# A change to a kernel

A Trainium2 kernel in Tile. Each change is traced through the code before it is run; then its result is given, and at the end why.

## The inputs

From the reference program:

~~~python
D_MODEL = 1024
BATCH = 1
SEQ = 128
DEPTH = 2
DEC_BATCH = 1
DEC_SEQ = 256
PAST_LEN = 128
GRID_W = 64
CONV_DIM = 512
CONV_K = 3
NA_HEADS = 8
NA_HD = 64
NA_WIN_R = 8
NA_WIN_C = 16
MLA_HEADS = 8
MLA_NOPE = 64
MLA_ROPE = 32
MLA_V = 64
Q_LORA = 256
KV_LORA = 128
FFN_DIM = 2816
N_BRANCH = 3
N_MOD = 9
ROPE_BASE = 10000.0
EPS = 1e-6
Q_BLOCK = 128
NEG_INF = -1e30
MLA_SCALE = (MLA_NOPE + MLA_ROPE) ** -0.5
NA_SCALE = NA_HD ** -0.5
IN_SPLITS = (CONV_DIM, CONV_DIM, CONV_DIM,
             NA_HEADS * NA_HD, NA_HEADS * NA_HD, NA_HEADS * NA_HD,
             Q_LORA, KV_LORA, MLA_ROPE,
             D_MODEL, D_MODEL, D_MODEL)
IN_DIM = 3 * CONV_DIM + 3 * NA_HEADS * NA_HD + Q_LORA + KV_LORA + MLA_ROPE + N_BRANCH * D_MODEL
kernel_name = "hybrid_diffusion_conv_na_mla_step"
~~~

The reference program's inputs, by name, type and shape:

~~~text
x_prompt: float32 [1, 128, 1024]
x_sample: float32 [1, 256, 1024]
cache_na_k: float32 [1, 2, 8, 128, 64]
cache_na_v: float32 [1, 2, 8, 128, 64]
cache_mla_ckv: float32 [1, 2, 128, 128]
cache_mla_krope: float32 [1, 2, 128, 32]
c: float32 [1, 1024]
c_ctx: float32 [1024]
w_ada: float32 [2, 1024, 9216]
b_ada: float32 [2, 9216]
norm_g: float32 [2, 3, 1024]
w_ffn1_gate: float32 [2, 1024, 2816]
w_ffn1_up: float32 [2, 1024, 2816]
w_ffn1_down: float32 [2, 2816, 1024]
w_ffn2_gate: float32 [2, 1024, 2816]
w_ffn2_up: float32 [2, 1024, 2816]
w_ffn2_down: float32 [2, 2816, 1024]
w_in: float32 [2, 1024, 6560]
conv_w: float32 [2, 3, 512]
conv_b: float32 [2, 512]
na_rpb: float32 [2, 8, 15, 31]
mla_qnorm: float32 [2, 256]
w_uq: float32 [2, 256, 768]
mla_kvnorm: float32 [2, 128]
w_ukv: float32 [2, 128, 1024]
w_conv_out: float32 [2, 512, 1024]
w_na_out: float32 [2, 512, 1024]
w_mla_out: float32 [2, 512, 1024]
w_o: float32 [2, 1024, 1024]
final_g: float32 [1024]
~~~

## The kernel

This version passes the check below.

~~~python
from contextlib import ExitStack
import numpy as np
import concourse.bass as bass
import concourse.tile as tile
from concourse import mybir
from concourse._compat import with_exitstack
F32 = mybir.dt.float32
F32R = mybir.dt.float32r
BF16 = mybir.dt.bfloat16
I32 = mybir.dt.int32
AF = mybir.ActivationFunctionType
ALU = mybir.AluOpType
AX = mybir.AxisListType
PSUM = bass.MemoryType.PSUM
P = 128
L = 2
D = 1024
KD = 8
F = 2816
KF = 22
NCTX = 128
NLAT = 256
TOK = NCTX + NLAT
PAST = 128
ALLK = TOK + PAST
GRID_W = 64
WIN_R, WIN_C = 8, 16
NMOD = 9
EPS = 1e-6
NA_SCALE = 0.125
MLA_SCALE = float(96 ** -0.5)
STREAMS = ((0, slice(0, NCTX)), (1, slice(NCTX, TOK)))
BPC = 8
RAW = 3
RAWA = 2
AHEAD = 3
SBUFS = AHEAD + 1
GROUP = 6
STEPS = {2: (0, 1, 0, 2, 1, 0), 3: (3, 2, 1, 4, 3, 2), 4: (5, 4, 3, 6, 5, 4), 5: (7, 6, 5, 7), 6: (6,), 7: (7,)}
START_STEPS = {4: (0, 1, 0, 2, 1, 0), 5: (3, 2, 1, 4, 3, 2), 6: (5, 4, 3, 6, 5, 4), 7: (7, 6, 5, 7, 6, 7)}
START = {0: 0, 1: 1, 3: 2, 5: 3}
O_B, O_C, O_X = 0, 512, 1024
O_Q, O_K, O_V = 1536, 2048, 2560
O_CQ, O_CKV, O_KR = 3072, 3328, 3456
O_G = 3488
SWAP = [8 + i if i < 8 else i - 8 for i in range(16)] + [24 + i if i < 8 else 8 + i for i in range(16)]
def plan():
    items = [("ahead", 1)]
    def blk(name, l, k, cols):
        items.append(("d", name, l, k * P, cols))
    def tile_of(name, l, kt, c0):
        for k in range(kt):
            blk(name, l, k, slice(c0, c0 + P))
    def place(name=None):
        items.append(("place", name))
    def ffn(l, n):
        g, u, dn = (f"w_ffn{1 + n // 2}_{x}" for x in ("gate", "up", "down"))
        start = (l, n) == (0, 0)
        for k in range(KD):
            if start and k in START:
                items.extend(("s", 0, m, START[k], i) for m in (1, 0) for i in range(2))
            for f in range(GROUP // 2):
                blk(g, l, k, slice(f * P, f * P + P))
                blk(u, l, k, slice(f * P, f * P + P))
        if start:
            items.append(("ahead", AHEAD))
        for f in range(GROUP // 2, KF):
            for k in range(KD):
                for name in (g, u):
                    blk(name, l, k, slice(f * P, f * P + P))
                if f > GROUP // 2 and k % 4 == 3:
                    place((l, n, "up"))
        for m in range(KD):
            for half in range(2):
                for k in range(half * KF // 2, (half + 1) * KF // 2):
                    blk(dn, l, k, slice(m * P, m * P + P))
                if m < KD - 1:
                    place()
    def mixers(l):
        kr = [O_KR + i for i in range(32)] + [O_KR + i for i in SWAP]
        for k in range(KD):
            for cols in (slice(O_CQ, O_CQ + P), slice(O_CQ + P, O_CKV), slice(O_CKV, O_KR), kr + kr,
                         slice(O_Q, O_Q + P), slice(O_Q + P, O_Q + 2 * P)):
                blk("w_in", l, k, cols)
        for base in (O_Q, O_K):
            for j in range(2 if base == O_Q else 0, 4):
                tile_of("w_in", l, KD, base + j * P)
        for j in range(4):
            blk("w_ukv", l, 0, [2 * j * 128 + 64 + x for x in range(64)]
                + [(2 * j + 1) * 128 + 64 + x for x in range(64)])
        conv = iter([(j, o) for j in range(4) for o in (O_C, O_X, O_B)])
        def query(h):
            q = [h * 96 + 64 + x for x in range(32)] + [h * 96 + 64 + x for x in SWAP]
            nope = [h * 96 + x for x in range(64)]
            for k in range(2):
                blk("w_uq", l, k, nope + q if h % 2 else q + nope)
            if h % 2 == 0:
                blk("w_ukv", l, 0, [(h + 1) * 128 + x for x in range(64)] + [h * 128 + x for x in range(64)])
        query(0)
        query(1)
        for i in (*range(8), *range(8, 18, 2)):
            if i + 2 < 8:
                query(i + 2)
            if i == 8:
                for k in range(KD):
                    for j in range(4):
                        blk("w_in", l, k, slice(O_V + j * P, O_V + j * P + P))
            for _ in range(FILL[i]):
                j, o = next(conv)
                tile_of("w_in", l, KD, o + j * P)
        for m in range(KD):
            for b in range(3):
                tile_of("w_in", l, KD, O_G + b * D + m * P)
                place()
            for name in ("w_conv_out", "w_na_out", "w_mla_out"):
                tile_of(name, l, 4, m * P)
            place()
        for m in range(KD):
            tile_of("w_o", l, KD, m * P)
    for l in range(L):
        ffn(l, 0)
        mixers(l)
        ffn(l, 2)
    return items
FILL = {0: 1, 1: 1, 2: 1, 3: 0, 4: 1, 5: 0, 6: 1, 7: 0, 8: 0, 10: 2, 12: 2, 14: 2, 16: 1}
def modulations():
    at = [x[1] for x in plan() if x[0] == "place"]
    up = max(i for i, x in enumerate(at) if x == (0, 0, "up"))
    first = [(0, 2), (0, 4), (0, 3)]
    rest = [(0, m) for m in (5, 7, 6, 8)] + [(1, m) for m in (1, 0, 2, 4, 3, 5, 7, 6, 8)]
    out = {}
    for vectors, lo, hi in ((first, 2, up), (rest, up + 1, int(len(at) * SPREAD))):
        tiles = [("a", *v, t) for v in vectors for t in range(KD)]
        for i, x in enumerate(tiles):
            out.setdefault(lo + i * (hi - lo) // len(tiles), []).append(x)
    return out
SPREAD = 0.8
ADA = modulations()
def chunks():
    items = plan()
    dense = [x for x in items if x[0] == "d"]
    dense += [dense[-1]] * (-len(dense) % BPC)
    order, n, done, ahead, places = [], 0, 0, 0, 0
    for x in items:
        if x[0] == "ahead":
            ahead = x[1]
        elif x[0] == "s":
            order.append(x)
        elif x[0] == "place":
            order.extend(ADA.get(places, []))
            places += 1
        else:
            while done * BPC < min((n // BPC + ahead + 1) * BPC, len(dense)):
                order.append(("d", dense[done * BPC:(done + 1) * BPC]))
                done += 1
            n += 1
    return order
def pack(inputs):
    order = chunks()
    out = np.empty((len(order), P, BPC * P), np.float32)
    for i, c in enumerate(order):
        if c[0] == "a":
            at = c[2] * D + c[3] * P
            out[i] = inputs["w_ada"][c[1], :, at:at + P].T
        elif c[0] == "s":
            at = c[2] * D + c[3] * 2 * P
            w = inputs["w_ada"][c[1], c[4] * D // 2:(c[4] + 1) * D // 2, at:at + 2 * P]
            out[i].reshape(P, 4, 2 * P)[:] = w.reshape(4, P, 2 * P).transpose(1, 0, 2)
        else:
            for b, (_, name, l, r, cols) in enumerate(c[1]):
                out[i, :, b * P:(b + 1) * P] = inputs[name][l][r:r + P, cols]
    return out
C_ID, C_ONE, C_CSE, C_CSO, C_CSK, C_PM, C_MASK, C_END = 0, 128, 256, 640, 1024, 1408, 1536, 1600
def constants():
    cst = np.zeros((P, C_END), np.float32)
    cst[:, C_ID:C_ID + P] = np.eye(P)
    cst[:, C_ONE:C_ONE + P] = 1.0
    inv = (1.0 / (np.float32(10000.0) ** (np.arange(8, dtype=np.float32) / np.float32(8)))).astype(np.float32)
    t = np.arange(NLAT)
    cos, sin = np.empty((32, NLAT), np.float32), np.empty((32, NLAT), np.float32)
    for half, pos in enumerate((t // GRID_W, t % GRID_W)):
        ang = pos.astype(np.float32)[None, :] * inv[:, None]
        for part, sign in ((0, -1.0), (1, 1.0)):
            r = half * 16 + part * 8
            cos[r:r + 8] = np.cos(ang)
            sin[r:r + 8] = sign * np.sin(ang)
    rope = np.zeros((64, TOK), np.float32)
    rope[:32, :NCTX] = 1.0
    rope[:32, NCTX:] = cos
    rope[32:, NCTX:] = sin
    cst[:, C_CSE:C_CSO] = np.concatenate([rope, np.ones((64, TOK), np.float32)])
    cst[:, C_CSO:C_CSK] = np.concatenate([np.ones((64, TOK), np.float32), rope])
    cst[:64, C_CSK:C_PM] = rope
    cst[:64, C_PM:C_MASK] = (np.arange(64)[:, None] % 32 == np.arange(P)[None, :] % 32)
    col = np.arange(GRID_W)
    start = np.clip(col - WIN_C // 2, 0, GRID_W - WIN_C)
    rel = col[None, :] - start[:, None]
    mask = np.where((rel >= 0) & (rel < WIN_C), 0.0, -1e30).astype(np.float32)
    cst[:, C_MASK:] = np.concatenate([mask, mask])
    return cst
V_C, V_BADA, V_NG, V_FG, V_CW, V_CB, V_QN, V_KN, V_END = 0, 16, 160, 208, 216, 240, 248, 252, 254
def vectors(x):
    def cols(a):
        return np.asarray(a).reshape(-1, P).T
    v = np.empty((P, V_END), np.float32)
    v[:, V_C:V_BADA:2] = cols(x["c_ctx"])
    v[:, V_C + 1:V_BADA:2] = cols(x["c"])
    v[:, V_BADA:V_NG] = cols(x["b_ada"])
    v[:, V_NG:V_FG] = cols(x["norm_g"])
    v[:, V_FG:V_CW] = cols(x["final_g"])
    v[:, V_CW:V_CB] = cols(x["conv_w"])
    v[:, V_CB:V_QN] = cols(x["conv_b"])
    v[:, V_QN:V_KN] = cols(x["mla_qnorm"])
    v[:, V_KN:] = cols(x["mla_kvnorm"])
    return v
class Ring:
    def __init__(self, order, size):
        self.order, self.size = order, size
        self.at = self.used = 0
class Weights:
    def __init__(self, nc, pool, src):
        self.nc, self.pool, self.src = nc, pool, src
        self.order = chunks()
        self.tiles = {}
        self.rings = {"raw": Ring([i for i, c in enumerate(self.order) if c[0] != "a"], RAW),
                      "rawa": Ring([i for i, c in enumerate(self.order) if c[0] == "a"], RAWA)}
        self.dense = [i for i, c in enumerate(self.order) if c[0] == "d"]
        self.adas = iter([i for i, c in enumerate(self.order) if c[0] in "as"])
        self.parts = {}
        self.split_at = 0
        self.n = 0
        self.ahead = 1
    def pump(self, tag, upto=None):
        ring = self.rings[tag]
        while ring.at < (upto or len(ring.order)):
            i = ring.order[ring.at]
            if self.order[i][0] == "s":
                self.tiles[i] = self.start.pop(0)
            elif ring.used < ring.size:
                self.tiles[i] = self.pool.tile([P, BPC * P], F32, tag=tag, bufs=ring.size, name=tag)
                ring.used += 1
            else:
                break
            self.nc.sync.dma_start(out=self.tiles[i], in_=self.src[i])
            ring.at += 1
    def release(self, i):
        tag = "rawa" if self.order[i][0] == "a" else "raw"
        del self.tiles[i]
        self.rings[tag].used -= 1
        self.pump(tag)
    def split(self, upto):
        nc = self.nc
        while self.split_at <= min(upto, len(self.dense) - 1):
            i = self.dense[self.split_at]
            raw = self.tiles[i]
            hi = self.pool.tile([P, BPC * P], F32R, tag="hi", bufs=SBUFS, name="hi")
            lo = self.pool.tile([P, BPC * P], F32R, tag="lo", bufs=SBUFS, name="lo")
            nc.scalar.copy(hi, raw)
            nc.vector.tensor_tensor(lo, raw, hi.bitcast(F32), op=ALU.subtract)
            self.parts[self.split_at] = (hi, lo)
            self.release(i)
            self.split_at += 1
    def prepare(self):
        self.split(self.n // BPC + self.ahead)
    def next(self, n=1):
        u, b = divmod(self.n, BPC)
        if b == 0:
            self.split(u + self.ahead)
            self.parts.pop(u - 1, None)
        assert b + n <= BPC
        self.n += n
        return tuple(x[:, b * P:(b + n) * P] for x in self.parts[u])
    def ada(self):
        i = next(self.adas)
        return i, self.order[i], self.tiles[i]
@with_exitstack
def step_kernel(ctx, tc, xT, cc, wst, cst_d, vec_d, rpb, ck_na, cv_na, ck_kv, ck_r, yd, o_k, o_v, o_ckv, o_kr):
    nc = tc.nc
    ctx.enter_context(tc.manual_schedule())
    base = ctx.enter_context(tc.tile_pool(name="base", bufs=1))
    psum = ctx.enter_context(tc.tile_pool(name="psum", bufs=8, space=PSUM))
    def ps():
        return psum.tile([P, 512], F32, tag="ps", name="ps")
    def wt(n=TOK):
        return base.tile([P, TOK], F32, tag="w", bufs=8, name="w")[:, :n]
    def small(n, dtype=F32):
        return base.tile([P, 16], dtype, tag="small", bufs=16, name="small")[:, :n]
    def mm3(out, w, x, start, stop):
        nc.tensor.matmul(out, w[0], x[0], start=start, stop=False)
        nc.tensor.matmul(out, w[0], x[1], start=False, stop=False)
        nc.tensor.matmul(out, w[1], x[0], start=False, stop=stop)
    def split(hi, lo, full):
        nc.scalar.copy(hi, full)
        nc.vector.tensor_tensor(lo, full, hi.bitcast(F32), op=ALU.subtract)
    cb = base.tile([P, 2, D], F32, name="cb")
    X = base.tile([P, KD, TOK], F32, name="X")
    vec = base.tile([P, V_END], F32, name="vec")
    cst = base.tile([P, C_END], F32, name="cst")
    nc.sync.dma_start(out=vec, in_=vec_d)
    nc.sync.dma_start(out=cst[:, :C_CSE], in_=cst_d[:, :C_CSE])
    ident = cst[:, C_ID:C_ID + P]
    ones = cst[:, C_ONE:C_ONE + P]
    W = Weights(nc, base, wst)
    up = base.tile([P, TOK + 4], F32, name="up")
    nc.gpsimd.memset(up, 0.0)
    mods = [base.tile([P, NMOD, KD, 2], F32, name=f"mod{l}") for l in range(L)]
    hh = base.tile([P, KD, TOK + 2], F32R, name="hh")
    hl = base.tile([P, KD, TOK + 2], F32R, name="hl")
    def add_bias(l, m, t, n):
        b = vec[:, V_BADA + (l * NMOD + m) * KD + t:][:, :n]
        mod = mods[l][:, m, t:t + n, :]
        nc.vector.tensor_tensor(mod, mod, b.unsqueeze(2).to_broadcast([P, n, 2]), op=ALU.add)
    def start_quarter(m, c, cz):
        acc = ps()
        for half in range(2):
            i, what, raw = W.ada()
            assert what == ("s", 0, m, c, half), (what, m, c, half)
            w = raw.rearrange("p (k n) -> p k n", k=4)
            for j in range(4):
                nc.tensor.matmul(acc[32 * j:32 * j + 32, 0:2 * P], cz[:, 4 * half + j, :], w[:, j, :],
                                 start=half == 0, stop=half == 1)
        t = wt(2 * P)
        nc.vector.tensor_copy(t, acc[:, 0:2 * P])
        def finish():
            tp = ps()
            for i in range(2):
                nc.tensor.transpose(tp[:, i * P:(i + 1) * P], t[:, i * P:(i + 1) * P], ident)
            nc.vector.tensor_reduce(mods[0][:, m, 2 * c:2 * c + 2, :],
                                    tp[:, 0:2 * P].rearrange("p (i j v) -> p i v j", i=2, j=4)[:, :, 0:2, :],
                                    axis=AX.X, op=ALU.add)
            add_bias(0, m, 2 * c, 2)
        return finish
    place = iter(range(10000))
    def ada():
        for _, l, m, t in ADA.get(next(place), []):
            i, what, w = W.ada()
            assert what == ("a", l, m, t), (what, l, m, t)
            for v in range(2):
                junk = base.tile([P, D], BF16, tag="junk", name="junk")
                nc.vector.scalar_tensor_tensor(junk, w, 1.0, cb[:, v], op0=ALU.mult, op1=ALU.mult,
                                               accum_out=mods[l][:, m, t, v:v + 1])
            W.release(i)
            if t == KD - 1:
                add_bias(l, m, 0, KD)
    def newton(v, y, a):
        nc.vector.tensor_scalar(a.bitcast(I32), v.bitcast(I32), 1, None, op0=ALU.logical_shift_right)
        nc.vector.tensor_scalar(y.bitcast(I32), a.bitcast(I32), -1, 0x5F3759DF, op0=ALU.mult, op1=ALU.add)
        for _ in range(3):
            nc.vector.tensor_tensor(a, y, y, op=ALU.mult)
            nc.vector.scalar_tensor_tensor(a, a, -0.5, v, op0=ALU.mult, op1=ALU.mult)
            nc.vector.scalar_tensor_tensor(y, a, 1.5, y, op0=ALU.add, op1=ALU.mult)
    def rsqrt(v, n):
        y = small(n)
        newton(v, y, small(n))
        return y
    def inverse_rms():
        ss = ps()
        for n, sq in enumerate(sums):
            nc.tensor.matmul(ss[:, :TOK], ones_r, sq, start=n == 0, stop=n == 1)
        v, a = wt(), wt()
        rb = base.tile([P, TOK], F32, tag="rb", name="rb")
        nc.vector.tensor_scalar(v, ss[:, :TOK], 1.0 / D, EPS, op0=ALU.mult, op1=ALU.add)
        newton(v, rb, a)
        return rb
    def rms_sums(parts):
        ss = ps()
        for j, (squares, _) in enumerate(parts):
            for i in range(3):
                for n, sq in enumerate(squares):
                    nc.tensor.matmul(ss[:, 3 * j + i:3 * j + i + 1], sq[:, i * P:(i + 1) * P], ones[:, 0:1],
                                     start=n == 0, stop=n == len(squares) - 1)
        n = 3 * len(parts)
        v = small(n)
        for j, (_, count) in enumerate(parts):
            nc.vector.tensor_scalar(v[:, 3 * j:3 * j + 3], ss[:, 3 * j:3 * j + 3], 1.0 / count, EPS,
                                    op0=ALU.mult, op1=ALU.add)
        y = rsqrt(v, n)
        return [y[:, 3 * j:3 * j + 3] for j in range(len(parts))]
    def everywhere(y):
        rb = ps()
        for i in range(3):
            nc.tensor.matmul(rb[:, i * P:(i + 1) * P], y[:, i:i + 1].to_broadcast([P, P]), ident, start=True, stop=True)
        return rb[:, :TOK]
    sumsq, sums = [], []
    ones_r = base.tile([P, P], F32R, name="ones_r")
    nc.scalar.copy(ones_r, ones)
    def split_squares():
        sums[:] = [base.tile([P, TOK], F32R, tag=x, name=x) for x in ("sqh", "sql")]
        split(sums[0], sums[1], sumsq[0])
    def add_square(t, last=False):
        if t == 0:
            sumsq[:] = [base.tile([P, TOK], F32, tag="acc", bufs=1, name="acc")]
            nc.scalar.activation(sumsq[0], X[:, 0, :], AF.Square)
        else:
            q = wt()
            nc.scalar.activation(q, X[:, t, :], AF.Square)
            if last:
                sumsq.append(q)
            else:
                nc.vector.tensor_tensor(sumsq[0], sumsq[0], q, op=ALU.add)
    A = {}
    def scales(l, idx, ts=slice(0, KD)):
        if ts.start == 0:
            A[0] = base.tile([P, KD, 2], F32, tag="A", bufs=2, name="A")
        m, g = mods[l], vec[:, V_NG + (l * 3 + idx) * KD:][:, ts]
        nc.vector.scalar_tensor_tensor(
            A[0][:, ts], m[:, 3 * idx + 1, ts], 1.0, g.unsqueeze(2).to_broadcast([P, ts.stop - ts.start, 2]),
            op0=ALU.add, op1=ALU.mult)
        b = m[:, 3 * idx, ts]
        nc.vector.tensor_copy(hh[:, ts, TOK:], b)
        nc.vector.tensor_tensor(hl[:, ts, TOK:], b, hh[:, ts, TOK:].bitcast(F32), op=ALU.subtract)
    def scaled(t):
        for s, sl in STREAMS:
            nc.scalar.activation(hh[:, t, sl], X[:, t, sl], AF.Copy, scale=A[0][:, t, s:s + 1])
        for s, sl in STREAMS:
            nc.vector.scalar_tensor_tensor(hl[:, t, sl], X[:, t, sl], A[0][:, t, s:s + 1],
                                           hh[:, t, sl].bitcast(F32), op0=ALU.mult, op1=ALU.subtract)
    def norm_tile(l, idx, t, rb):
        h = wt()
        nc.vector.tensor_tensor(h, X[:, t, :], rb, op=ALU.mult)
        yield
        for s, sl in STREAMS:
            nc.scalar.activation(h[:, sl], h[:, sl], AF.Identity, bias=mods[l][:, 3 * idx, t, s:s + 1],
                                 scale=A[0][:, t, s:s + 1])
        yield
        split(hh[:, t, :TOK], hl[:, t, :TOK], h)
        yield
    def first_group(l, idx, pool=None):
        steps = START_STEPS if pool else STEPS
        at_rms = 3 if pool else 1
        if pool:
            cz = pool.tile([P, KD, 32], F32, name="cz")
            nc.vector.memset(cz, 0.0)
            nc.scalar.activation(cz[:, :, 0:2], vec[:, V_C:V_BADA].rearrange("p (k v) -> p k v", v=2), AF.Silu)
        rest = {}
        def start(c):
            for finish in rest.pop(c):
                finish()
            scales(0, 0, slice(2 * c, 2 * c + 2))
            if c == 0:
                W.split(0)
            for t in (2 * c, 2 * c + 1):
                scaled(t)
            if c < 2:
                add_square(2 * c)
                add_square(2 * c + 1)
        out = [ps() for _ in range(GROUP)]
        for k in range(KD):
            if pool and k in START:
                rest[START[k]] = [start_quarter(m, START[k], cz) for m in (1, 0)]
                if k == 0:
                    start(0)
            for j, o in enumerate(out):
                if pool and k % 2 and k < KD - 1 and j == 2:
                    W.prepare()
                    start(k // 2 + 1)
                mm3(o[:, :TOK + 2], W.next(), (hh[:, k, :], hl[:, k, :]), k == 0, k == KD - 1)
            if pool and k == 2:
                for t in range(4, KD):
                    add_square(t)
                split_squares()
            if k == at_rms:
                rb = inverse_rms()
                tiles = [norm_tile(l, idx, t, rb) for t in range(KD)]
            for t in steps.get(k, ()):
                next(tiles[t])
        b = small(2 * GROUP)
        for j, o in enumerate(out):
            nc.vector.tensor_copy(b[:, 2 * j:2 * j + 2], o[:, TOK:TOK + 2])
        return out, rb, b
    def kt(h, k):
        return h[0][:, k, :TOK], h[1][:, k, :TOK]
    def dense_tile(h, n=KD, halfway=None):
        out = ps()
        for k in range(n):
            if halfway and k == n // 2:
                halfway()
            mm3(out[:, :TOK], W.next(), kt(h, k), k == 0, k == n - 1)
        return out
    def update(l, idx, half, following):
        g = base.tile([P, KD, 2], F32, tag="G", bufs=2, name="G")
        nc.vector.tensor_scalar(g, mods[l][:, 3 * idx + 2], half, None, op0=ALU.mult)
        def one(t, out):
            for s, sl in STREAMS:
                nc.vector.scalar_tensor_tensor(X[:, t, sl], out[:, sl], g[:, t, s:s + 1], X[:, t, sl],
                                               op0=ALU.mult, op1=ALU.add)
            W.prepare()
            add_square(t, not following and t == KD - 1)
            if following:
                scaled(t)
                if t == KD - 1:
                    split_squares()
            else:
                nc.scalar.activation(X[:, t, :], X[:, t, :], AF.Copy, scale=vec[:, V_FG + t:V_FG + t + 1])
        if following:
            scales(*following)
        return one
    def ffn(l, idx):
        h = hh, hl
        start = (l, idx) == (0, 0)
        if start:
            with tc.tile_pool(name="start", bufs=1, reuse_waits="tile") as pool:
                W.start = [pool.tile([P, BPC * P], F32, name=f"s{i}") for i in range(16)]
                for t, upto in ((0, 5), (2, 10), (4, 12), (6, 16)):
                    W.pump("raw", upto)
                    nc.sync.dma_start(out=X[:, t:t + 2, :], in_=xT[:, t:t + 2, :])
                W.pump("raw")
                out, rb, b = first_group(l, idx, pool)
            W.ahead = AHEAD
            W.pump("rawa")
            nc.scalar.dma_start(out=cb, in_=cc.unsqueeze(0).to_broadcast([P, 2, D]))
        else:
            out, rb, b = first_group(l, idx)
        with tc.tile_pool(name=f"ffn{l}{idx}", bufs=1, reuse_waits="tile") as pool:
            ah = pool.tile([P, KF, TOK], F32R, name="ah")
            al = pool.tile([P, KF, TOK], F32R, name="al")
            def act(f, g, u):
                s, p = wt(), wt()
                nc.scalar.activation(s, g[:, :TOK], AF.Silu)
                nc.vector.tensor_tensor(p, s, u[:, :TOK], op=ALU.mult)
                split(ah[:, f, :], al[:, f, :], p)
            def late(f):
                s, p = wt(), wt()
                nc.vector.tensor_tensor(s, out[2 * f][:, :TOK], rb, op=ALU.mult)
                nc.vector.tensor_tensor(p, out[2 * f + 1][:, :TOK], rb, op=ALU.mult)
                for i, sl in STREAMS:
                    nc.scalar.activation(s[:, sl], s[:, sl], AF.Silu, bias=b[:, 4 * f + i:4 * f + i + 1])
                for i, sl in STREAMS:
                    nc.vector.scalar_tensor_tensor(p[:, sl], p[:, sl], b[:, 4 * f + 2 + i:4 * f + 3 + i],
                                                   s[:, sl], op0=ALU.add, op1=ALU.mult)
                split(ah[:, f, :], al[:, f, :], p)
            def pair(f):
                g, u = ps(), ps()
                for k in range(KD):
                    x, xl = kt(h, k)
                    gw, uw = W.next(), W.next()
                    for i, (part, y) in enumerate(((0, x), (0, xl), (1, x))):
                        for o, w in ((g, gw), (u, uw)):
                            nc.tensor.matmul(o[:, :TOK], w[part], y, start=k == 0 and i == 0,
                                             stop=k == KD - 1 and i == 2)
                    if k == 3 and group:
                        group.pop(0)()
                    if f > GROUP // 2 and k % 4 == 3:
                        ada()
                return g, u
            group = [lambda f=f: late(f) for f in range(GROUP // 2)]
            if start:
                group[-1:] = [group[-1], lambda: nc.scalar.activation(cb, cb, AF.Silu)]
            for f in range(GROUP // 2, KF):
                act(f, *pair(f))
                if group:
                    group.pop(0)()
                if start and f == GROUP // 2 + 1:
                    nc.scalar.dma_start(out=cst[:, C_CSE:], in_=cst_d[:, C_CSE:])
            one = update(l, idx, 0.5, (l, 1) if idx == 0 else (l + 1, 0) if l + 1 < L else None)
            for t in range(KD):
                last = t == KD - 1
                one(t, dense_tile((ah, al), KF, None if last else ada))
                if not last:
                    ada()
    def mixers(l):
        h = hh, hl
        outer = ExitStack()
        keep = outer.enter_context(tc.tile_pool(name=f"keep{l}", bufs=1, reuse_waits="tile"))
        o_conv = keep.tile([P, 4, TOK], F32, name="o_conv")
        o_na = keep.tile([P, 4, TOK], F32, name="o_na")
        o_mla = keep.tile([P, 4, TOK], F32, name="o_mla")
        with tc.tile_pool(name=f"att{l}", bufs=1, reuse_waits="tile") as pool:
            attention(l, h, pool, o_conv, o_na, o_mla)
        with tc.tile_pool(name=f"mix{l}", bufs=1, reuse_waits="tile") as pool:
            parts = []
            for n, o in enumerate((o_conv, o_na, o_mla)):
                hi = pool.tile([P, 4, TOK], F32R, name=f"oh{n}")
                lo = pool.tile([P, 4, TOK], F32R, name=f"ol{n}")
                for j in range(4):
                    split(hi[:, j, :], lo[:, j, :], o[:, j, :])
                parts.append((hi, lo))
            zh = pool.tile([P, KD, TOK], F32R, name="zh")
            zl = pool.tile([P, KD, TOK], F32R, name="zl")
            for m in range(KD):
                gates = []
                for b in range(3):
                    g = dense_tile(h)
                    s = wt()
                    nc.scalar.activation(s, g[:, :TOK], AF.Sigmoid)
                    gates.append(s)
                    ada()
                z = None
                for b in range(3):
                    o = dense_tile(parts[b], 4)
                    p = gates[b]
                    nc.vector.tensor_tensor(p, p, o[:, :TOK], op=ALU.mult)
                    if z is not None:
                        nc.vector.tensor_tensor(p, z, p, op=ALU.add)
                    z = p
                split(zh[:, m, :], zl[:, m, :], z)
                ada()
            one = update(l, 1, 1.0, (l, 2))
            for t in range(KD):
                one(t, dense_tile((zh, zl)))
        outer.close()
    def attention(l, h, pool, o_conv, o_na, o_mla):
        kna = pool.tile([P, 4, ALLK], F32, tag="A8", bufs=3, name="kna")
        qna = pool.tile([P, 4, TOK], F32, name="qna")
        ckc = pool.tile([P, PAST], F32, name="ckc")
        R = pool.tile([64, ALLK], F32, name="R")
        nc.gpsimd.memset(R[32:64, TOK:], 0.0)
        nc.gpsimd.dma_start(out=kna[:, :, TOK:], in_=ck_na[l])
        nc.gpsimd.dma_start(out=ckc, in_=ck_kv[l])
        nc.gpsimd.dma_start(out=R[0:32, TOK:], in_=ck_r[l])
        biases = {}
        def bias(heads):
            for hd in heads:
                t = biases[hd] = pool.tile([P, 2, TOK], F32, tag="C3", bufs=2, name="bias")
                nc.gpsimd.memset(t[:, :, NLAT:], 0.0)
                nc.gpsimd.dma_start(out=t[:, :, 0:NLAT], in_=rpb[l, hd])
            for hd in heads:
                for qt in range(2):
                    d = biases[hd][:, qt, 0:NLAT].rearrange("p (r c) -> p r c", r=4)
                    nc.gpsimd.tensor_tensor(d, d, cst[:, C_MASK:C_END].unsqueeze(1).to_broadcast([P, 4, 64]),
                                            op=ALU.add)
        low, rb, b = first_group(l, 1)
        cq = [wt(), wt()]
        ckv_raw = wt()
        krp = wt()
        qs, q2, ks = wt(), wt(), wt()
        def late(j, t, sq=None):
            nc.vector.tensor_tensor(t, low[j][:, :TOK], rb, op=ALU.mult)
            for i, sl in STREAMS:
                nc.scalar.activation(t[:, sl], t[:, sl], AF.Identity, bias=b[:, 2 * j + i:2 * j + i + 1],
                                     scale=NA_SCALE if j >= 4 else 1.0)
            if sq is not None:
                nc.scalar.activation(sq, t, AF.Square)
        def query(j):
            o = dense_tile(h)
            nc.scalar.activation(qna[:, j, :], o[:, :TOK], AF.Copy, scale=NA_SCALE)
        def key(j):
            o = dense_tile(h)
            nc.scalar.copy(kna[:, j, :TOK], o[:, :TOK])
        query(2)
        late(0, cq[0], qs)
        late(1, cq[1], q2)
        nc.vector.tensor_tensor(qs, qs, q2, op=ALU.add)
        late(2, ckv_raw, ks)
        query(3)
        late(3, krp)
        nc.vector.tensor_tensor(R[:, :TOK], krp[0:64, :], cst[0:64, C_CSK:C_PM], op=ALU.mult)
        nc.sync.dma_start(out=o_kr[l], in_=krp[0:32, 0:NCTX])
        key(0)
        rms = rms_sums([([qs], 256), ([ks], 128)])
        nc.vector.tensor_scalar(b[:, 8:12], b[:, 8:12], NA_SCALE, None, op0=ALU.mult)
        late(4, qna[:, 0, :])
        late(5, qna[:, 1, :])
        key(1)
        key(2)
        rq, rk = [everywhere(y) for y in rms]
        ckh = pool.tile([P, ALLK], F32R, name="ckh")
        ckl = pool.tile([P, ALLK], F32R, name="ckl")
        split(ckh[:, TOK:], ckl[:, TOK:], ckc)
        ckv = wt()
        nc.vector.scalar_tensor_tensor(ckv, ckv_raw, vec[:, V_KN + l:][:, :1], rk,
                                       op0=ALU.mult, op1=ALU.mult)
        nc.sync.dma_start(out=o_ckv[l], in_=ckv[:, 0:NCTX])
        cqh = pool.tile([P, 2, TOK], F32R, tag="C3", bufs=2, name="cqh")
        cql = pool.tile([P, 2, TOK], F32R, tag="C3", bufs=2, name="cql")
        for j in range(2):
            nc.vector.scalar_tensor_tensor(cq[j], cq[j], vec[:, V_QN + 2 * l + j:][:, :1], rq,
                                           op0=ALU.mult, op1=ALU.mult)
        split(ckh[:, :TOK], ckl[:, :TOK], ckv)
        for j in range(2):
            split(cqh[:, j, :], cql[:, j, :], cq[j])
        key(3)
        nc.sync.dma_start(out=o_k[l], in_=kna[:, :, 0:NCTX])
        def na_values():
            v = na["v"] = pool.tile([P, 4, 512], F32, tag="A8", bufs=3, name="vna")
            nc.gpsimd.dma_start(out=v[:, 3, :], in_=cv_na[l])
            vps = [ps() for _ in range(3)]
            for k in range(KD):
                wh, wl = W.next(4)
                for i, o in enumerate(vps):
                    xh, xl = (x[:, i * P:(i + 1) * P] for x in kt(h, k))
                    nc.tensor.matmul(o, xh, wh, start=k == 0, stop=False)
                    nc.tensor.matmul(o, xl, wh, start=False, stop=False)
                    nc.tensor.matmul(o, xh, wl, start=False, stop=k == KD - 1)
            for i, o in enumerate(vps):
                nc.scalar.copy(v[:, i, :], o)
            nc.sync.dma_start(out=o_v[l], in_=v[:, 0, :])
        def conv_steps():
            for j in range(4):
                c = dense_tile(h)
                cs = wt()
                nc.scalar.copy(cs, c[:, :TOK])
                yield
                x = dense_tile(h)
                u = up
                nc.vector.tensor_tensor(u[:, 1:1 + NCTX], cs[:, :NCTX], x[:, :NCTX], op=ALU.mult)
                nc.vector.tensor_tensor(u[:, 3 + NCTX:3 + TOK], cs[:, NCTX:], x[:, NCTX:TOK], op=ALU.mult)
                y = o_conv[:, j, :]
                def w(i):
                    return vec[:, V_CW + (l * 3 + i) * 4 + j:][:, :1]
                for s, sl in STREAMS:
                    at, n = sl.start + 2 * s, sl.stop - sl.start
                    nc.vector.tensor_scalar(y[:, sl], u[:, at:at + n], w(0), vec[:, V_CB + l * 4 + j:][:, :1],
                                            op0=ALU.mult, op1=ALU.add)
                    for i in (1, 2):
                        nc.vector.scalar_tensor_tensor(y[:, sl], u[:, at + i:at + i + n], w(i), y[:, sl],
                                                       op0=ALU.mult, op1=ALU.add)
                yield
                b = dense_tile(h)
                nc.vector.tensor_tensor(y, y, b[:, :TOK], op=ALU.mult)
                yield
        conv = conv_steps()
        probs, probsT, queries, mla, na = {}, {}, {}, {}, {}
        def scores(heads):
            near = heads[0] >= 8
            scale = 1.0 if near else MLA_SCALE
            operands, tiles = [], []
            for i in heads:
                if near:
                    r, j = slice(64 * (i % 2), 64 * (i % 2) + 64), i % 8 // 2
                    operands.append((qna[r, j, :], kna[r, j, :]))
                else:
                    operands.append((queries.pop(i), mla["k"][:, i % 4, :]))
                s = ps(), ps()
                tiles.append((s[0][:, :TOK], s[1][:, :TOK], s[0][:, TOK:]))
            for j in range(3):
                for (q, k), s in zip(operands, tiles):
                    if j < 2:
                        nc.tensor.matmul(s[j], q[:, NCTX + j * P:NCTX + (j + 1) * P], k[:, NCTX:], start=True, stop=True)
                    else:
                        nc.tensor.matmul(s[2], q[:, :NCTX], k[:, :NCTX], start=True, stop=True)
            cols = [slice(0, TOK), slice(TOK, 2 * TOK), slice(2 * TOK, 2 * TOK + NCTX)]
            n = 3 * len(heads)
            mx, nm, sm, rs = small(n), small(n), small(n), small(n)
            for a, (i, s) in enumerate(zip(heads, tiles)):
                probs[i] = pool.tile([P, 2 * TOK + NCTX], F32, tag="prob", bufs=2, name="prob")
                for j in range(3):
                    m = mx[:, 3 * a + j:3 * a + j + 1]
                    if near and j < 2:
                        nc.vector.tensor_tensor_reduce(
                            out=probs[i][:, cols[j]], in0=s[j], in1=biases[i % 8][:, j, :], scale=1.0, scalar=-3.0e38,
                            op0=ALU.add, op1=ALU.max, accum_out=m)
                    else:
                        nc.vector.tensor_reduce(m, s[j], axis=AX.X, op=ALU.max)
            nc.vector.tensor_scalar(nm, mx, -scale, None, op0=ALU.mult)
            for a, (i, s) in enumerate(zip(heads, tiles)):
                for j in range(3):
                    c = 3 * a + j
                    src = probs[i][:, cols[j]] if near and j < 2 else s[j]
                    nc.scalar.activation(probs[i][:, cols[j]], src, AF.Exp, bias=nm[:, c:c + 1], scale=scale,
                                         accum_out=sm[:, c:c + 1])
            nc.vector.reciprocal(rs, sm)
            for a, i in enumerate(heads):
                for j in range(3):
                    c = 3 * a + j
                    p = probs[i][:, cols[j]]
                    nc.vector.tensor_scalar(p, p, rs[:, c:c + 1], None, op0=ALU.mult)
                biases.pop(i - 8, None)
        def transposed(i):
            p = probs.pop(i)
            t = pool.tile([P, 7, P], F32, tag="probT", bufs=2, name="probT")
            for lo_, n in ((0, 3), (3, 4)):
                o = ps()
                for j in range(n):
                    nc.tensor.transpose(o[:, j * P:(j + 1) * P], p[:, (lo_ + j) * P:(lo_ + j + 1) * P], ident)
                nc.scalar.copy(t[:, lo_:lo_ + n, :], o[:, :n * P].rearrange("p (j c) -> p j c", j=n))
            probsT[i] = t
        def values(i):
            hd = i % 8
            v, dst = (na["v"], o_na) if i >= 8 else (mla["v"], o_mla)
            o = ps()
            t = [probsT.pop(i), probsT.pop(i + 1)]
            def lhs(tok, e):
                return v[:, tok, 64 * (hd + e):64 * (hd + e) + 64]
            for kk in range(3):
                for e in range(2):
                    nc.tensor.matmul(o[64 * e:64 * e + 64, NCTX:TOK], lhs(1 + kk, e), t[e][:, kk:kk + 4:3, :],
                                     start=kk == 0, stop=kk == 2)
            for e in range(2):
                nc.tensor.matmul(o[64 * e:64 * e + 64, :NCTX], lhs(0, e), t[e][:, 6, :], start=True, stop=True)
            nc.vector.tensor_copy(dst[:, hd // 2, :], o[:, :TOK])
        def mla_values():
            v = mla["v"] = pool.tile([P, 4, 512], F32, tag="A8", bufs=3, name="vmla")
            wh, wl = W.next(4)
            for i in range(4):
                o = ps()
                xh, xl = ckh[:, i * P:(i + 1) * P], ckl[:, i * P:(i + 1) * P]
                nc.tensor.matmul(o, xh, wh, start=True, stop=False)
                nc.tensor.matmul(o, xl, wh, start=False, stop=False)
                nc.tensor.matmul(o, xh, wl, start=False, stop=True)
                (nc.scalar.copy if i % 2 else nc.vector.tensor_copy)(v[:, i, :], o)
        def mla_query(hd):
            if hd == 0:
                k = mla["k"] = pool.tile([P, 4, ALLK], F32, tag="A8", bufs=3, name="kmla")
                kr = ps()
                nc.tensor.matmul(kr, cst[0:64, C_PM:C_MASK], R, start=True, stop=True)
                nc.scalar.copy(k[0:64, 0::2, :], kr[0:64, :].unsqueeze(1).to_broadcast([64, 2, ALLK]))
                nc.scalar.copy(k[64:128, 1::2, :], kr[64:128, :].unsqueeze(1).to_broadcast([64, 2, ALLK]))
            o = dense_tile((cqh, cql), 2)
            q = pool.tile([P, TOK], F32, tag="qmla", bufs=3, name="qmla")
            cs = cst[:, C_CSO:C_CSK] if hd % 2 else cst[:, C_CSE:C_CSO]
            nc.vector.tensor_tensor(q, o[:, :TOK], cs, op=ALU.mult)
            queries[hd] = q
            if hd % 2 == 0:
                o = ps()
                mm3(o, W.next(), (ckh, ckl), True, True)
                nc.scalar.copy(mla["k"][64:128, hd % 4, :], o[64:128, :])
                nc.scalar.copy(mla["k"][0:64, hd % 4 + 1, :], o[0:64, :])
        mla_values()
        mla_query(0)
        mla_query(1)
        for i in range(8):
            scores([i])
            if i + 2 < 8:
                mla_query(i + 2)
            if i == 6:
                bias([0, 1])
            for _ in range(FILL[i]):
                next(conv)
            if i >= 3 and i % 2:
                values(i - 3)
            if i >= 1:
                transposed(i - 1)
        for i in range(8, 18, 2):
            if i > 8:
                transposed(i - 2)
                transposed(i - 1)
            if i < 16:
                scores([i, i + 1])
                if i < 14:
                    bias([i - 6, i - 5])
            if i == 8:
                transposed(7)
                na_values()
            for _ in range(FILL[i]):
                next(conv)
            values(i - 2)
        assert next(conv, None) is None
    for l in range(L):
        ffn(l, 0)
        mixers(l)
        ffn(l, 2)
    out = [[ps(), ps()] for _ in range(3)]
    def turn(ts):
        for t in ts:
            for i in range(3):
                o = out[i][t // 4][:, t % 4 * P:t % 4 * P + P]
                nc.tensor.transpose(o, X[:, t, i * P:(i + 1) * P], ident)
    turn(range(4))
    [r] = rms_sums([(sumsq, D)])
    turn(range(4, KD))
    y = X.rearrange("p t c -> p (t c)").rearrange("p (i h c) -> p i h c", i=3, h=2)
    for i in range(3):
        nc.scalar.activation(y[:, i, 0, :], out[i][0], AF.Copy, scale=r[:, i:i + 1])
        nc.vector.tensor_scalar(y[:, i, 1, :], out[i][1], r[:, i:i + 1], None, op0=ALU.mult)
        nc.sync.dma_start(out=yd[:, i], in_=y[:, i])
def kernel(**inputs):
    import concourse.bacc as bacc
    from concourse.bass_utils import run_bass_kernel_spmd as run
    x = {k: np.asarray(v) for k, v in inputs.items()}
    xall = np.concatenate([x["x_prompt"][0], x["x_sample"][0]], axis=0)
    col, row = np.arange(GRID_W), np.arange(NLAT // GRID_W)
    dc = np.clip(col[None, :] - col[:, None] + WIN_C - 1, 0, 2 * WIN_C - 2)
    dr = row[None, :] - row[:, None] + WIN_R - 1
    rpb = x["na_rpb"][:, :, dr[:, None, :, None], dc[None, :, None, :]].reshape(L, 8, 2, P, NLAT)
    arrays = {
        "xT": xall.T.reshape(KD, P, TOK).transpose(1, 0, 2),
        "cc": np.stack([x["c_ctx"], x["c"][0]]),
        "wst": pack(x),
        "cst": constants(),
        "vec": vectors(x),
        "rpb": rpb.transpose(0, 1, 3, 2, 4),
        "ck_na": x["cache_na_k"][0].transpose(0, 1, 3, 2).reshape(L, 4, P, PAST).transpose(0, 2, 1, 3),
        "cv_na": x["cache_na_v"][0].transpose(0, 2, 1, 3).reshape(L, PAST, 512),
        "ck_kv": x["cache_mla_ckv"][0].transpose(0, 2, 1),
        "ck_r": x["cache_mla_krope"][0].transpose(0, 2, 1),
    }
    arrays = {k: np.ascontiguousarray(v) for k, v in arrays.items()}
    outs = {"y": (P, 3, 2, 512), "o_k": (L, P, 4, NCTX), "o_v": (L, NCTX, 512), "o_ckv": (L, P, NCTX),
            "o_kr": (L, 32, NCTX)}
    nc = bacc.Bacc("TRN2", target_bir_lowering=False, num_devices=1)
    args = [nc.dram_tensor(k, v.shape, F32, kind="ExternalInput").ap() for k, v in arrays.items()]
    args += [nc.dram_tensor(k, s, F32, kind="ExternalOutput").ap() for k, s in outs.items()]
    with tile.TileContext(nc) as tc:
        step_kernel(tc, *args)
    r = run(nc, [arrays], core_ids=[0]).results[0]
    y = r["y"].reshape(P, 3, D).transpose(1, 0, 2).reshape(TOK, D)
    na_k = r["o_k"].transpose(0, 2, 1, 3).reshape(L, 8, 64, NCTX).transpose(0, 1, 3, 2)
    na_v = r["o_v"].reshape(L, NCTX, 8, 64).transpose(0, 2, 1, 3)
    return (y[:NCTX][None], y[NCTX:][None], na_k[None], na_v[None],
            r["o_ckv"].transpose(0, 2, 1)[None], r["o_kr"].transpose(0, 2, 1)[None])
~~~

## The check

Each version is built for the chip and then run in the instruction-level simulator with its race detector on. The run must end, and the outputs must be finite and agree with the reference within bounds. A version can fail by a data race, a semaphore race, a deadlock, NaN or inf, wrong values, a read of memory that it has not written, or a refusal by the build. The simulator fills memory that was never written with NaN and refuses most reads of bytes that still belong to an earlier tile. Tile gives a tile its slot at its first write; tiles of one tag take their slots in the order in which the code first writes them, while other ready work may be reordered; a deadlock over slots is found when the kernel is built.

## Change 1, to the kernel above

~~~diff
--- before.py
+++ after.py
@@ -37,15 +37,16 @@
 SBUFS = AHEAD + 1
 GROUP = 6
 STEPS = {2: (0, 1, 0, 2, 1, 0), 3: (3, 2, 1, 4, 3, 2), 4: (5, 4, 3, 6, 5, 4), 5: (7, 6, 5, 7), 6: (6,), 7: (7,)}
-START_STEPS = {4: (0, 1, 0, 2, 1, 0), 5: (3, 2, 1, 4, 3, 2), 6: (5, 4, 3, 6, 5, 4), 7: (7, 6, 5, 7, 6, 7)}
-START = {0: 0, 1: 1, 3: 2, 5: 3}
+START_STEPS = {5: (0, 1, 0, 2, 1, 0, 3), 6: (2, 1, 4, 3, 2, 5, 4, 3, 6), 7: (5, 4, 7, 6, 5, 7, 6, 7)}
+START = {(0, 0): ((0,), (0, 0)), (0, 2): ((1,), (0, 5)), (1, 0): ((2, 3), (1, 2)), (3, 0): ((4, 5), (3, 2)),
+         (5, 0): ((6, 7), (5, 2))}
 O_B, O_C, O_X = 0, 512, 1024
 O_Q, O_K, O_V = 1536, 2048, 2560
 O_CQ, O_CKV, O_KR = 3072, 3328, 3456
 O_G = 3488
 SWAP = [8 + i if i < 8 else i - 8 for i in range(16)] + [24 + i if i < 8 else 8 + i for i in range(16)]
 def plan():
-    items = [("ahead", 1)]
+    items = [("ahead", 0)]
     def blk(name, l, k, cols):
         items.append(("d", name, l, k * P, cols))
     def tile_of(name, l, kt, c0):
@@ -57,9 +58,11 @@
         g, u, dn = (f"w_ffn{1 + n // 2}_{x}" for x in ("gate", "up", "down"))
         start = (l, n) == (0, 0)
         for k in range(KD):
-            if start and k in START:
-                items.extend(("s", 0, m, START[k], i) for m in (1, 0) for i in range(2))
             for f in range(GROUP // 2):
+                if start and (k, 2 * f) in START:
+                    items.extend(("s", 0, m, t) for t in START[k, 2 * f][0] for m in (1, 0))
+                    if f:
+                        items.append(("ahead", 1))
                 blk(g, l, k, slice(f * P, f * P + P))
                 blk(u, l, k, slice(f * P, f * P + P))
         if start:
@@ -163,9 +166,9 @@
             at = c[2] * D + c[3] * P
             out[i] = inputs["w_ada"][c[1], :, at:at + P].T
         elif c[0] == "s":
-            at = c[2] * D + c[3] * 2 * P
-            w = inputs["w_ada"][c[1], c[4] * D // 2:(c[4] + 1) * D // 2, at:at + 2 * P]
-            out[i].reshape(P, 4, 2 * P)[:] = w.reshape(4, P, 2 * P).transpose(1, 0, 2)
+            at = c[2] * D + c[3] * P
+            w = inputs["w_ada"][c[1], :, at:at + P]
+            out[i].reshape(P, KD, P)[:] = w.reshape(KD, P, P).transpose(1, 0, 2)
         else:
             for b, (_, name, l, r, cols) in enumerate(c[1]):
                 out[i, :, b * P:(b + 1) * P] = inputs[name][l][r:r + P, cols]
@@ -304,31 +307,36 @@
     up = base.tile([P, TOK + 4], F32, name="up")
     nc.gpsimd.memset(up, 0.0)
     mods = [base.tile([P, NMOD, KD, 2], F32, name=f"mod{l}") for l in range(L)]
+    spool = []
     hh = base.tile([P, KD, TOK + 2], F32R, name="hh")
     hl = base.tile([P, KD, TOK + 2], F32R, name="hl")
     def add_bias(l, m, t, n):
         b = vec[:, V_BADA + (l * NMOD + m) * KD + t:][:, :n]
         mod = mods[l][:, m, t:t + n, :]
         nc.vector.tensor_tensor(mod, mod, b.unsqueeze(2).to_broadcast([P, n, 2]), op=ALU.add)
-    def start_quarter(m, c, cz):
-        acc = ps()
-        for half in range(2):
-            i, what, raw = W.ada()
-            assert what == ("s", 0, m, c, half), (what, m, c, half)
-            w = raw.rearrange("p (k n) -> p k n", k=4)
-            for j in range(4):
-                nc.tensor.matmul(acc[32 * j:32 * j + 32, 0:2 * P], cz[:, 4 * half + j, :], w[:, j, :],
-                                 start=half == 0, stop=half == 1)
-        t = wt(2 * P)
-        nc.vector.tensor_copy(t, acc[:, 0:2 * P])
+    def start_tiles(ts, cz):
+        acc, n = ps(), len(ts)
+        for a, t in enumerate(ts):
+            for m in (1, 0):
+                i, what, raw = W.ada()
+                assert what == ("s", 0, m, t), (what, m, t)
+                w = raw.rearrange("p (k n) -> p k n", k=KD)
+                at = slice((n * m + a) * P, (n * m + a + 1) * P)
+                for k in range(KD):
+                    j = k % 4
+                    nc.tensor.matmul(acc[32 * j:32 * j + 32, at], cz[:, k, :], w[:, k, :], start=k < 4, stop=k >= 4)
+        x = spool[0].tile([P, 4 * P], F32, tag="st", bufs=2, name="st")[:, :2 * n * P]
+        nc.vector.tensor_copy(x, acc[:, :2 * n * P])
         def finish():
             tp = ps()
-            for i in range(2):
-                nc.tensor.transpose(tp[:, i * P:(i + 1) * P], t[:, i * P:(i + 1) * P], ident)
-            nc.vector.tensor_reduce(mods[0][:, m, 2 * c:2 * c + 2, :],
-                                    tp[:, 0:2 * P].rearrange("p (i j v) -> p i v j", i=2, j=4)[:, :, 0:2, :],
-                                    axis=AX.X, op=ALU.add)
-            add_bias(0, m, 2 * c, 2)
+            for i in range(2 * n):
+                nc.tensor.transpose(tp[:, i * P:(i + 1) * P], x[:, i * P:(i + 1) * P], ident)
+            for m in range(2):
+                nc.vector.tensor_reduce(mods[0][:, m, ts[0]:ts[0] + n, :],
+                                        tp[:, n * m * P:n * (m + 1) * P].rearrange(
+                                            "p (i j v) -> p i v j", i=n, j=4)[:, :, 0:2, :],
+                                        axis=AX.X, op=ALU.add)
+                add_bias(0, m, ts[0], n)
         return finish
     place = iter(range(10000))
     def ada():
@@ -433,27 +441,42 @@
             nc.vector.memset(cz, 0.0)
             nc.scalar.activation(cz[:, :, 0:2], vec[:, V_C:V_BADA].rearrange("p (k v) -> p k v", v=2), AF.Silu)
         rest = {}
-        def start(c):
-            for finish in rest.pop(c):
-                finish()
-            scales(0, 0, slice(2 * c, 2 * c + 2))
-            if c == 0:
+        if pool:
+            spool[:] = [pool]
+            warm = pool.tile([P, 512], BF16, name="warm")
+            nc.vector.memset(warm, 0.0)
+            def busy(n):
+                o = ps()
+                for _ in range(n):
+                    nc.tensor.matmul(o, warm[:, 0:P], warm, start=True, stop=True)
+            busy(10)
+        def start(ts, finish):
+            finish()
+            n = len(ts)
+            scales(0, 0, slice(ts[0], ts[0] + n))
+            if ts[0] == 0:
                 W.split(0)
-            for t in (2 * c, 2 * c + 1):
+            for t in ts:
                 scaled(t)
-            if c < 2:
-                add_square(2 * c)
-                add_square(2 * c + 1)
+            if ts[0] < 4:
+                for t in ts:
+                    add_square(t)
         out = [ps() for _ in range(GROUP)]
         for k in range(KD):
-            if pool and k in START:
-                rest[START[k]] = [start_quarter(m, START[k], cz) for m in (1, 0)]
-                if k == 0:
-                    start(0)
             for j, o in enumerate(out):
-                if pool and k % 2 and k < KD - 1 and j == 2:
-                    W.prepare()
-                    start(k // 2 + 1)
+                if pool and (k, j) in START:
+                    ts, at = START[k, j]
+                    if ts[0]:
+                        nc.sync.dma_start(out=X[:, ts[0]:ts[-1] + 1, :], in_=xT[:, ts[0]:ts[-1] + 1, :])
+                    rest[at] = ts, start_tiles(ts, cz)
+                    if k == 0:
+                        busy(4)
+                if pool and (k, j) in rest:
+                    if k and k < KD - 1:
+                        W.prepare()
+                    start(*rest.pop((k, j)))
+                    if (k, j) == (0, 0):
+                        busy(6)
                 mm3(o[:, :TOK + 2], W.next(), (hh[:, k, :], hl[:, k, :]), k == 0, k == KD - 1)
             if pool and k == 2:
                 for t in range(4, KD):
@@ -501,9 +524,8 @@
         if start:
             with tc.tile_pool(name="start", bufs=1, reuse_waits="tile") as pool:
                 W.start = [pool.tile([P, BPC * P], F32, name=f"s{i}") for i in range(16)]
-                for t, upto in ((0, 5), (2, 10), (4, 12), (6, 16)):
-                    W.pump("raw", upto)
-                    nc.sync.dma_start(out=X[:, t:t + 2, :], in_=xT[:, t:t + 2, :])
+                W.pump("raw", 2)
+                nc.sync.dma_start(out=X[:, 0, :], in_=xT[:, 0, :])
                 W.pump("raw")
                 out, rb, b = first_group(l, idx, pool)
             W.ahead = AHEAD
@@ -846,9 +868,17 @@
             for i in range(3):
                 o = out[i][t // 4][:, t % 4 * P:t % 4 * P + P]
                 nc.tensor.transpose(o, X[:, t, i * P:(i + 1) * P], ident)
-    turn(range(4))
-    [r] = rms_sums([(sumsq, D)])
-    turn(range(4, KD))
+    turn(range(2))
+    ss = ps()
+    for n, sq in enumerate(sumsq):
+        for i in range(3):
+            nc.tensor.matmul(ss[:, 3 * n + i:3 * n + i + 1], sq[:, i * P:(i + 1) * P], ones[:, 0:1],
+                             start=True, stop=True)
+    v0, v = small(3), small(3)
+    nc.vector.tensor_scalar(v0, ss[:, 0:3], 1.0 / D, EPS, op0=ALU.mult, op1=ALU.add)
+    nc.vector.scalar_tensor_tensor(v, ss[:, 3:6], 1.0 / D, v0, op0=ALU.mult, op1=ALU.add)
+    r = rsqrt(v, 3)
+    turn(range(2, KD))
     y = X.rearrange("p t c -> p (t c)").rearrange("p (i h c) -> p i h c", i=3, h=2)
     for i in range(3):
         nc.scalar.activation(y[:, i, 0, :], out[i][0], AF.Copy, scale=r[:, i:i + 1])
~~~

### Trace

1. Hunks in order.
- Tables: `START_STEPS` now starts at k=5. `START` is keyed (k, j) and gives tiles plus a finishing place.
- `plan`: ahead begins at 0, and "s" items are per tile t. `pack`: an "s" chunk is now eight [128,128] blocks.
- `start_tiles` replaces `start_quarter`: one `ps` bank, and tag "st" (2 slots) instead of `wt`.
- `first_group`: a `warm` tile, `busy` matmuls into `ps` tiles, a new `start`, and the X loads moved inside the loop.
- `ffn`: before `first_group` only X[:, 0] is loaded.
- Tail: the sums of two squares go to separate columns of one bank.

2. Chunk order against use. With ahead 0, the order is s(t0,m1), s(t0,m0), dense 0, s(t1) twice, dense 1 (at n=4, ahead now 1), s(t2,t3) four times, dense 2 (n=8), dense 3 (n=16), s(t4,t5), dense 4 (n=24), s(t6,t7). `W.pump("raw", 2)` takes the two t0 chunks. The full pump runs through dense 2 and breaks at dense 3 with three slots used. Does a later "s" chunk lack a tile? `W.split(0)` releases dense 0, and that pumps dense 3 and the t4, t5 chunks. The first `W.next` splits dense 1, which pumps dense 4 and the t6, t7 chunks. The "s" tiles total 2+2+4+4+4 = 16, equal to the `W.start` list. `W.ada()` meets them in the order t, then m in (1, 0), as the assert asks.

3. Layout of `start_tiles`. `out[i].reshape(P, KD, P)` holds w[k*128+p, c] at [p, k, c], and the kernel reads `w[:, k, :]` against `cz[:, k, :]`. Column tile j gets k=j with start and k=j+4 with stop. For n=2, `at` covers (2m+a)*128, so at most 512 fp32 columns: one bank. Can a later start spoil an earlier sum? The Trainium skill's PSUM page says a `first_mm` clears the written bits of the whole bank on the quadrants touched, not the data. Each (t, m) pair is complete before the next opens, and the four j within one pair lie in four different quadrants. The data survives.

4. `finish`. For n=1, `x` is 256 columns, with two transposes. The reduce views `tp[:, m*128:(m+1)*128]` as i=1, j=4, v=32 and sums over j for v=0:2, giving [P,1,2]; the target `mods[0][:, m, t:t+1, :]` is [P,1,2]. For n=2 it is [P,2,2] on both sides. Then `add_bias` adds the bias once per m. Shapes agree.

5. PSUM slots. `out` takes its slots only at first writes. At (0,0) the `busy` banks, acc and tp come before any `out` write. At (0,2) out0 and out1 are live, plus acc. At (0,5) five are live plus acc and tp. From k=1 on six are held, leaving two for acc, tp and the `inverse_rms` bank. Each of these is read and freed by VectorE work that needs no further `out` write. No cycle shows.

6. `warm` and space. `warm` is zeroed over all 512 bf16 columns before `busy` reads it; both matmul operands are bf16 with 512 fp32 outputs, which is legal. The base pool sums to 130,824 bytes. The start pool is 65,536 + 1,024 (`cz`) + 4,096 (`st`) + 1,024 (`warm`) = 71,680, total 202,504 against about 208 KiB usable (212,992). It fits.

7. X loads, a moved write, so every read needs its place checked. Writers in program order:
- before `first_group`: `nc.sync.dma_start(out=X[:, 0, :], in_=xT[:, 0, :])`;
- (0,2): X[:, 1:2]; (1,0): X[:, 2:4]; (3,0): X[:, 4:6]; (5,0): X[:, 6:8], each from `if ts[0]:`.

Readers in `start`: t0 at (0,0), t1 at (0,5), t2 and t3 at (1,2), t4 and t5 at (3,2), t6 and t7 at (5,2). Each follows its load, so `scaled` and the squares of tiles 0 to 3 are in order.

8. Is there another reader of X[:, 4:8]? The unchanged lines after the inner loop are `if pool and k == 2:`, `for t in range(4, KD):`, `add_square(t)`, then `split_squares()`. They execute at the end of k=2. The load of tiles 4 and 5 is traced at k=3, j=0, and that of 6 and 7 at k=5, j=0. So `nc.scalar.activation(q, X[:, t, :], AF.Square)` for t=4..7 reads columns that nothing has written. Previously the loop over `((0, 5), (2, 10), (4, 12), (6, 16))` loaded all of X before `first_group`; that loop is removed.

9. Could dependency tracking cure this? Dependencies follow traced order, so the read at k=2 has no producer, and the later load becomes a write after that read. It is made to wait behind the Square rather than come first. X belongs to the single-buffer base pool and nothing earlier filled those bytes, so they hold the simulator's fill. The values enter `sumsq[0]`, then `sums`, then `rb` at `k == at_rms` (3), and from there every gate and up tile. This is certain on every schedule.

10. Remaining places. Every tile occurs exactly three times across `START_STEPS`; the norm steps begin after k=5, after the last load, and tile 7 is overwritten only after its matmuls at k=7. The tail writes `ss` columns 0:3 and 3:6, each by a single start-and-stop matmul, and `sumsq` has two entries there. `scalar_tensor_tensor` takes one PSUM input and `v0` from SBUF. The tail holds six banks plus `ss`. These hold.

11. Weighing. One fault stands, and it is met early: the squares of tiles 4 to 7 are traced at k=2, ahead of their loads at k=3 and k=5. The forecast is a failure by a read of memory never written. If the simulator names the consequence instead, it would be NaN spreading from that same Square through `rb`.

Verdict before the run: it reads memory that it has not written, or goes out of bounds (chance of passing: 4 in 100).

### Result

The version read memory that it had not written, or went out of bounds.

~~~text
RuntimeError: Attempt to read data for sbuf tensor X_64 (id: 7) accessed memory that's uninitialized
~~~

## Trying a fix

Step 8 found this: the unwritten `X_64` is the base tile `X`, and the likely reader is the Square of tiles 4 to 7 under `if pool and k == 2:`. A repair has to supply all loads first. Moving only the squares would leave `inverse_rms()` at k=3 without `sums`, so both move to k=5.

~~~diff
--- before.py
+++ after.py
@@ -436,5 +436,5 @@
     def first_group(l, idx, pool=None):
         steps = START_STEPS if pool else STEPS
-        at_rms = 3 if pool else 1
+        at_rms = 5 if pool else 1
         if pool:
             cz = pool.tile([P, KD, 32], F32, name="cz")
@@ -479,5 +479,5 @@
                         busy(6)
                 mm3(o[:, :TOK + 2], W.next(), (hh[:, k, :], hl[:, k, :]), k == 0, k == KD - 1)
-            if pool and k == 2:
+            if pool and k == 5:
                 for t in range(4, KD):
                     add_square(t)
~~~

At the end of k=5 all of `X` has been loaded, the last part at (5,0). The squares, their split, the sum and then the first norm steps of `START_STEPS` follow in that order. Six `out` banks plus one for `ss` fit in eight, and at most three norm tiles share the eight `w` slots. Space is unchanged. A second fault hidden in the reworked start or tail is the remaining risk, judged small. Chance of passing: 88 in 100.

The patched version passed the check.

The run confirms that the squares and `inverse_rms()` at the end of k=5 leave no unwritten read and hide no second fault in the simulator; the patched version was not run on a chip. It is a cure. In program order the squares now come after the matmuls of k=3 to k=5, and `rb` after those of k=4 and k=5. Squaring tiles 4 to 7 inside `start` was another place, untried.

## Why change 1 failed

The rule that decides is that Tile's dependencies follow the traced order, so a load traced after a read cannot feed it. The message names only the tensor `X_64`; the code gives the reader, and the pass with that read moved bears it out. Before the change the loop that loaded all of `X` ahead of `first_group` protected the k=2 block. A chip would be harmed too, though not run: the Square would take leftover SBUF bytes into `sumsq`, then `rb`, and so into wrong values.

The trace in hindsight. The forecast was right, by the real cause. Steps 8 and 9 decided it.

Step 2 is false in one number: "dense 1 (at n=4, ahead now 1)". Only two blocks precede the f=1 place, so dense 1 is queued at n=2; the chunk order stands.

The space total of 202,504 bytes, the 16 start tiles and the three visits per tile recount correctly. No step rested on left-out lines. The patched version keeps the new PSUM use, start-tile layout and tail sums, so its pass supports steps 3 to 6 and 10 in the simulator only, with no hunk tested alone.

To carry over. When a bulk load is split and moved into a loop, list every reader of the tile by its traced iteration, including unchanged blocks such as the k=2 squares, and check each against the new place of its load.
